# A change to a kernel

A Trainium2 kernel in raw Bass. Each change is traced through the code before it is run; then its result is given, and at the end why.

## The inputs

From the reference program:

~~~python
D_MODEL = 1024
BATCH = 1
SEQ = 256
DEPTH = 1
CHUNK = 64
CONV_DIM = D_MODEL
CONV_WIDTH = 31
GLA_HEADS = 4
GLA_DK = D_MODEL // 2
GLA_DV = D_MODEL
GLA_HK = GLA_DK // GLA_HEADS
GLA_HV = GLA_DV // GLA_HEADS
GATE_RANK = 16
GATE_TAU = 16.0
N_GROUPS = 8
EXPERTS_PER_GROUP = 8
N_EXPERTS = N_GROUPS * EXPERTS_PER_GROUP
TOP_K = 2
D_EXPERT = D_MODEL // 2
MOE_BLOCK = 128
LN_EPS = 1e-5
RMS_EPS = 1e-6
DEEPNORM_ALPHA = (2.0 * DEPTH) ** 0.25
DEEPNORM_BETA = (8.0 * DEPTH) ** -0.25
IN_SPLITS = (CONV_DIM, CONV_DIM, GLA_DK, GLA_DK, GLA_DV, GLA_DV, GATE_RANK, D_MODEL, D_MODEL)
D_IN_PROJ = sum(IN_SPLITS)
N_BRANCH = 4
BRANCH_W = D_MODEL // N_BRANCH
NEG_BIG = -1e30
LOG_FLOOR = 1e-30
HG_HEADS = 4
HG_DK = 128
HG_DV = BRANCH_W // HG_HEADS
POOL_WINDOWS = (2, 4, 8, 16)
POOL_GROUP = BRANCH_W // len(POOL_WINDOWS)
SA_HEADS = 4
SA_DH = BRANCH_W // SA_HEADS
IDX_HEADS = 8
IDX_DH = 64
TOPK_MAX = 256
Q_BLOCK = 128
N_MEM = 256
MEM_HEADS = 4
N_IN = sum(SPLIT_SIZES)
def setup_inputs(seed=0):
    out = dict(first_inputs(seed))
    for name, value in second_inputs(seed + 1).items():
        if name != "x":
            out[name + "_2"] = value
    return out
def setup_inputs(seed=0):
    import zlib
    import numpy as np
    out = dict(_drawn_inputs(seed))
    spreads = {}
    factors = {'b_in': 2.784,
     'conv_b': 3.034,
     'conv_ln_b': 4.501,
     'b_conv_out': 3.788,
     'b_gate_up': 2.757,
     'gla_norm_g': 2.8,
     'b_router_group': 5.668,
     'b_router_expert': 5.751,
     'norm_mem_2': 4.41}
    for name, (base, spread) in spreads.items():
        noise = np.random.default_rng([zlib.crc32(name.encode()), seed]).standard_normal(out[name].shape)
        drawn = base * np.exp(spread * noise) if base else spread * noise
        out[name] = __import__('jax').numpy.asarray(drawn.astype(out[name].dtype))
    for name, factor in factors.items():
        out[name] = (out[name] * factor).astype(out[name].dtype)
    return out
~~~

## The kernel

This version passes the check below. Parts that the changes do not touch are left out, as marked.

~~~python
from contextlib import ExitStack
import numpy as np
import concourse.bass as bass
from concourse import mybir
F32 = mybir.dt.float32
F32R = mybir.dt.float32r
I32 = mybir.dt.int32
ALU = mybir.AluOpType
ACT = mybir.ActivationFunctionType
AX = mybir.AxisListType.X
P = 128
T = 256
TT = T // P
D = 1024
DT = D // P
CHUNK = 64
NC = T // CHUNK
CW = 31
PAD = CW - 1
GH = 4
GDK, GDV, RANK = 512, 1024, 16
NG, EPG, NE = 8, 8, 64
DE = 512
ET = DE // P
SLOTS = 32
# ... lines 26 to 43 left out
O_A, O_G, O_Q, O_K, O_V, O_R, O_F = 0, 1024, 2048, 2560, 3072, 4096, 5120
O_GA, O_GB = 5136, 6160
Z_HQ, Z_HF, Z_HI, Z_PZ, Z_SK, Z_IQ3 = 0, 512, 1024, 1536, 2048, 2560
N_IN2 = 3016
VEC_SIZES = dict(b_a=8, b_g=8, b_q=4, b_r=8, b_f=1, b_ga=8, b_gb=8, conv_w=8 * CW, conv_b=8, cln_g=8,
                 cln_b=8, b_co=8, gla_g=8, b_out=8, ln1_g=8, ln1_b=8, ln2_g=8, ln2_b=8, lb=4,
# ... lines 50 to 98 left out
class Banks:
    def __init__(self, sem, name):
        self.full = [sem(f"{name}_full{b}") for b in range(8)]
        self.free = [sem(f"{name}_free{b}") for b in range(8)]
        self.uses, self.place, self.turn = [0] * 8, {}, 0
    def take(self, pe, group):
        b = self.turn % 8
        self.turn += 1
# ... lines 107 to 109 left out
        self.place[group] = (b, self.uses[b])
        return b
    def wait_full(self, eng, group):
        b, n = self.place[group]
        eng.wait_ge(self.full[b], n)
        return b
    def wait_read(self, eng, group):
        b, n = self.place[group]
        eng.wait_ge(self.free[b], n)
    def free_of(self, group):
        return self.free[self.place[group][0]]
class Ring:
    def __init__(self, sem, name, slabs, slots, first=0):
        self.slots, self.first = slots, first
# ... lines 124 to 127 left out
        for i, s in enumerate(slabs):
            before = self.count[slabs[i - slots]] if i >= slots else 0
            self.count[s] = before + 16 * (2 if s.startswith("br") else 0 if s == "a0" else 1)
# ... lines 131 to 133 left out
    def slot(self, slab):
        return (self.first + self.index[slab]) % self.slots
# ... lines 136 to 142 left out
class Line:
    def __init__(self, eng):
        self.eng, self.count = eng, {}
    def done(self, ins, sem):
        ins.then_inc(sem, 1)
        self.count[sem.name] = self.count.get(sem.name, 0) + 1
        self.eng.wait_ge(sem, self.count[sem.name])
# ... lines 150 to 157 stand in the diff
IN_COLS = dict(a0=O_A, a1=O_A + 512, g0=O_G, g1=O_G + 512, k=O_K, q=O_Q, v0=O_V, v1=O_V + 512,
               r0=O_R, r1=O_R + 512, ga0=O_GA, ga1=O_GA + 512, gb0=O_GB, gb1=O_GB + 512)
class Chip:
    def __init__(self, nc, ctx, d):
        self.nc, self.ctx, self.d = nc, ctx, d
        self.names, self.lines = {}, {}
        sb = lambda name, cols, dt=F32: ctx.enter_context(nc.sbuf_tensor(name, [P, cols], dt))
        with nc.sbuf_tensor("shared", [P, SHARED_COLS], F32) as self.shared:
            pass
        self.parts_of = sb("parts", SHARED_COLS, F32R)
        self.ring = sb("ring", RING2 * SLOT_COLS)
        self.arena = sb("arena", 4 * 2048)
# ... lines 170 to 176 stand in the diff
        self.banks1 = self.banks2 = Banks(self.sem, "bank")
        self.ring1 = Ring(self.sem, "ring1", SLABS1, RING2, first=RING1_FIRST)
        self.ring2 = Ring(self.sem, "ring2", SLABS2, RING2, first=RING2_FIRST)
    def sem(self, name):
        if name not in self.names:
            self.names[name] = self.ctx.enter_context(self.nc.semaphore(name))
        return self.names[name]
    def line(self, name, eng):
        return self.lines.setdefault(name, Line(eng))
    def A(self, slot, cols=2048, at=0):
        if slot >= 4:
            a = (slot - 4) * 2048 + at
            return self.shared[:, a:a + cols]
        return self.arena[:, slot * 2048 + at:slot * 2048 + at + cols]
    def parts(self, slot, cols=2048, at=0):
        a = (slot - 4) * 2048 + at
        return self.parts_of[:, a:a + cols]
    def ring_cols(self, at, cols):
        if at >= RING2 * SLOT_COLS:
            a = at - RING2 * SLOT_COLS + 8 * 2048
            return self.shared[:, a:a + cols]
        return self.ring[:, at:at + cols]
    def tiles(self, slot, n, w=T, at=0):
        return self.A(slot, n * w, at).rearrange("p (k t) -> p k t", k=n)
    def c(self, name):
        a, n = CON[name]
        return self.con[:, a:a + n]
# ... lines 204 to 206 left out
    def v(self, name, i=0, n=1):
        a = VEC[name][0] + i
        return self.vec[:, a:a + n]
    def row(self, name, at=0, n=None):
        a, m = ROW[name]
        return self.rowbuf[32:33, a + at:a + at + (m if n is None else n)]
    def w_gate_up(self):
        return self.rowbuf[0:RANK + 1, 0:GDK]
    def f_low(self, rows=RANK):
# ... lines 216 to 221 stand in the diff
        return self.ring_cols(slot * SLOT_COLS, SLOT_COLS).rearrange("p (k n) -> p k n", k=k)
def pe_group(K, pe, banks, group, weights, acts, out=(slice(0, P), slice(0, T)), bias=None):
    b = banks.take(pe, group)
    o = K.psum[out[0], b, out[1]]
    n = len(weights)
    for k in range(n):
        m = pe.matmul(o, weights[k], acts[k], start=(k == 0), stop=(k == n - 1 and bias is None))
    if bias is not None:
        m = pe.matmul(o, K.con[32:33, CON["ones"][0]:CON["ones"][0] + P], bias, start=False, stop=True)
    m.then_inc(banks.full[b], 1)
def pe_slab_tiles(K, pe, banks, ring, slab, groups, acts, first=0, last=True):
    w = K.slab(ring.wait_landed(pe, slab))
    for m, group in enumerate(groups):
        c = (first + m) * P
        pe_group(K, pe, banks, group, [w[:, k, c:c + P] for k in range(DT)], [acts[:, k, :] for k in range(DT)])
    if last:
        ring.last_group[slab] = groups[-1]
def pe_mean_by_tile(K, pe, banks, group, x, sem):
    b = banks.take(pe, group)
    for j in range(DT):
        pe.wait_ge(K.sem(sem), j + 1)
        m = pe.matmul(K.psum[:, b, 0:T], K.c("j1024"), x[:, j, :], start=(j == 0), stop=(j == DT - 1))
    m.then_inc(banks.full[b], 1)
def act_squares(K, line, out, x, wanted, sem):
    for m in range(DT):
        line.eng.wait_ge(K.sem(wanted), m + 1)
        line.done(line.eng.activation(out[:, m, :], x[:, m, :], ACT.Square), K.sem(sem))
def act_affine(K, line, out, x, gain, shift, wanted, sem):
    for m in range(DT):
        line.eng.wait_ge(K.sem(wanted), m + 1)
        line.done(line.eng.activation(out[:, m, :], x[:, m, :], ACT.Identity, bias=K.v(shift, m), scale=K.v(gain, m)),
                  K.sem(sem))
def dve_centre(K, line, banks, group, x, sem):
    b = banks.wait_full(line.eng, group)
    for m in range(DT):
        ins = line.eng.tensor_tensor(x[:, m, :], x[:, m, :], K.psum[:, b, 0:T], ALU.subtract)
        if m < DT - 1:
            line.done(ins, K.sem(sem))
        else:
            line.read(ins, banks, group)
            line.eng.sem_inc(K.sem(sem), 1)
# ... lines 263 to 266 left out
def act_std(K, line, banks, group, out, eps):
    b = banks.wait_full(line.eng, group)
    line.read(line.eng.activation(out, K.psum[:, b, 0:T], ACT.Sqrt, bias=K.c(eps)), banks, group)
def dve_rstd(K, line, banks, group, out):
    banks.wait_read(line.eng, group)
    line.done(line.eng.reciprocal(out, out), K.sem("reciprocals"))
def wide(ap, n):
    p, w = ap.shape
    return ap.unsqueeze(1).to_broadcast([p, n, w])
# ... lines 276 to 288 stand in the diff
        k = 2 if self.SLABS[n // 4] in self.ROWS else DT
        return self.K.parts(12 + n % self.BUFS, 1024, 1024 * low).rearrange("p (k n) -> p k n", k=k)
    def source(self, eng, n):
        slab, i = self.SLABS[n // 4], n % 4
        w = self.K.slab(self.K.ring1.wait_landed(eng, slab))
        return w[:, 2 * i:2 * i + 2, :] if slab in self.ROWS else w[:, :, i * P:(i + 1) * P]
    def wait_read(self, eng, n):
        slab, i = self.SLABS[n // 4], n % 4
        if slab not in self.ROWS:
            name = slab[:-1] if slab[-1] in "01" else slab
            self.K.banks1.wait_full(eng, f"{name}{i + (4 if slab[-1] == '1' else 0)}")
        elif i == 3:
            self.K.banks1.wait_full(eng, f"{slab}_{TT - 1}")
        else:
            eng.wait_ge(self.K.sem("rows_read"), 3 * self.ROWS.index(slab) + i + 1)
    def high(self, L, n):
        src = self.source(L.eng, n)
        if n >= self.BUFS:
            self.wait_read(L.eng, n - self.BUFS)
        L.done(L.eng.activation(self.part(n, 0), src, ACT.Copy), self.K.sem("in_high"))
    def low(self, L, n):
# ... lines 310 to 321 stand in the diff
    tiles = lambda name, a, n: [f"{name}{m}" for m in range(a, a + n)]
    q = K.tiles(5, GH)
    k = K.tiles(5, TT, GDK, GH * T)
    v = K.tiles(6, TT, GDV)
    la = K.tiles(10, TT, GDK)
    kdec = K.tiles(10, TT, GDK, TT * GDK)
    state = K.tiles(2, GH, 256, 1024)
    pe.wait_ge(S("x_in"), 16)
    w = K.slab(R.slot("a0"))
    for m in range(4):
        pe.wait_ge(S(f"first_in{m}"), 16)
# ... lines 333 to 340 stand in the diff
            for j in range(DT):
                ins = three_passes(pe, K.psum[:, b, 0:T], [split.part(n, i)[:, j, :] for i in range(2)],
                                   [p[:, j, :] for p in split.x], j == 0, j == DT - 1)
            ins.then_inc(B.full[b], 1)
    pe.wait_ge(S("x_low"), DT)
    for slab, name, a in (("g0", "g", 0), ("a1", "a", 4), ("g1", "g", 4)):
        slab_tiles(slab, name, a)
    pe.wait_ge(S("params_in"), 80)
    wf = K.wf[:, :].rearrange("p (k r) -> p k r", k=DT)
    pe_group(K, pe, B, "f", [wf[:, j, :] for j in range(DT)], [x[:, j, :] for j in range(DT)],
             out=(slice(0, RANK), slice(0, T)))
    def rows(slab, name, bias):
        banks = [B.take(pe, f"{name}_{t}") for t in range(TT)]
        for t in range(TT):
            pe.matmul(K.psum[:, banks[t], :], K.con[32:33, CON["ones"][0]:CON["ones"][0] + P], bias,
                      start=True, stop=False)
        for i in range(4):
            n = split.unit(slab) + i
            split.wait_low(pe, n)
            w = split.part(n, 0), split.part(n, 1)
            for t in range(TT):
                for j in range(2):
                    xt = [p[:, 2 * i + j, t * P:(t + 1) * P] for p in split.x]
                    ins = three_passes(pe, K.psum[:, banks[t], :], xt, [p[:, j, :] for p in w], False, i == 3 and j == 1)
                if i == 3:
                    ins.then_inc(B.full[banks[t]], 1)
            if i < 3:
# ... lines 368 to 382 stand in the diff
    b = B.take(pe, "chunk_sum")
    for h in range(GH):
        for t in range(TT):
# ... lines 386 to 399 stand in the diff
        for pair in range(2):
            b = B.take(pe, f"kv{c}_{pair}")
            for h in (2 * pair, 2 * pair + 1):
# ... lines 403 to 410 stand in the diff
                m = pe.matmul(K.psum[:, b, (2 * h + half) * CHUNK:(2 * h + half + 1) * CHUNK],
# ... lines 412 to 429 stand in the diff
        w = K.slab(R.wait_landed(pe, f"wo{s}"))
        for m in range(4):
            b = B.take(pe, f"wo{4 * s + m}")
            for j in range(DT):
                if s == m == 0:
                    pe.wait_ge(S("merged1"), j + 1)
                ins = pe.matmul(K.psum[:, b, 0:T], w[:, j, m * P:(m + 1) * P], m8[:, j, :], start=(j == 0),
                                stop=(j == DT - 1))
            ins.then_inc(B.full[b], 1)
        R.last_group[f"wo{s}"] = f"wo{4 * s + 3}"
        pe.drain().then_inc(S(f"moe_read{4 + s}"), 1)
    pe_mean_by_tile(K, pe, B, "ln1_mean", K.tiles(1, DT), "pre_ln1")
    pe_mean_by_tile(K, pe, B, "ln1_var", K.tiles(3, DT), "ln1_squares")
def block1_act(K, act):
    B, S, L = K.banks1, K.sem, K.line("act", act)
    ps = K.psum
    sg = K.tiles(4, DT)
    def evac(group, out, func, bias=0.0, scale=1.0, rows=slice(0, P), cols=slice(0, T)):
        b = B.wait_full(act, group)
        L.read(act.activation(out, ps[rows, b, cols], func, bias=bias, scale=scale), B, group)
    split, x = InSplit(K), K.tiles(0, DT)
    act.wait_ge(S("x_in"), 16)
    for m in range(DT):
        L.done(act.activation(split.x[0][:, m, :], x[:, m, :], ACT.Copy), S("x_high"))
    act.wait_ge(S("params_in"), 80)
    k, v, q = K.tiles(5, TT, GDK, GH * T), K.tiles(6, TT, GDV), K.tiles(5, GH)
    soft = K.tiles(10, TT, GDK)
    logit = K.tiles(10, TT, GDK, TT * GDK)
    def softplus(t):
        evac(f"z_{t}", logit[:, t, :], ACT.Copy, cols=slice(0, 512))
        L.done(act.activation(soft[:, t, :], logit[:, t, :], ACT.Abs), S("soft_steps"))
        L.done(act.activation(soft[:, t, :], soft[:, t, :], ACT.Exp, scale=-1.0), S("soft_steps"))
        L.done(act.activation(soft[:, t, :], soft[:, t, :], ACT.Ln, bias=1.0), S("soft"))
    def outputs(slab, i):
        if slab in ("g0", "g1"):
            m = i + 4 * int(slab[1])
            evac(f"g{m}", sg[:, m, :], ACT.Sigmoid, bias=K.v("b_g", m))
        elif slab == "k":
            if i == 0:
                act.wait_ge(S("ones_row"), 1)
                evac("f", K.f_low(), ACT.Identity, bias=K.vec[0:RANK, VEC["b_f"][0]:VEC["b_f"][0] + 1],
                     rows=slice(0, RANK))
            if i == 3:
# ... lines 473 to 479 stand in the diff
                softplus(i)
            if i == 3:
                for t in range(TT):
                    evac(f"v{n}_{t}", v[:, t, 512 * n:512 * n + 512], ACT.Copy, cols=slice(0, 512))
        elif slab in ("r0", "r1"):
            m = i + 4 * int(slab[1])
            evac(f"r{m}", K.tiles(7, DT)[:, m, :], ACT.Silu, bias=K.v("b_r", m))
# ... lines 487 to 521 stand in the diff
    act_squares(K, L, K.tiles(3, DT), h1, "ln1_centred", "ln1_squares")
    act_std(K, L, B, "ln1_var", K.rstd(0), "ln_eps")
    act_affine(K, L, K.tiles(0, DT), h1, "ln1_g", "ln1_b", "ln1_scaled", "x1")
def block1_dve(K, dve):
    B, S, L = K.banks1, K.sem, K.line("dve", dve)
    ps = K.psum
    u = upad(K)
    L.done(dve.memset(K.f_low(RANK + 1), 1.0), S("ones_row"))
    L.done(dve.memset(u[:, :, 0:PAD], 0.0), S("pad"))
    sg = K.tiles(4, DT)
    split, x = InSplit(K), K.tiles(0, DT)
    dve.wait_ge(S("x_in"), 16)
    for m in range(DT):
        dve.wait_ge(S("x_high"), m + 1)
# ... lines 536 to 588 stand in the diff
            kv = ps[:, b, 256 * (h % 2):256 * (h % 2) + 256]
            if c == 0:
                ins = dve.tensor_copy(state[:, h, :], kv)
            else:
                B.wait_full(dve, f"o{c - 1}")
                ins = dve.scalar_tensor_tensor(state[:, h, :], state[:, h, :], dec[:, h, c:c + 1], kv,
                                               ALU.mult, ALU.add)
            if h % 2:
                L.read(ins, B, g)
# ... lines 598 to 626 stand in the diff
        L.done(dve.scalar_tensor_tensor(h1[:, m, :], x[:, m, :], ALPHA1, h1[:, m, :], ALU.mult, ALU.add), S("pre_ln1"))
    dve_centre(K, L, B, "ln1_mean", h1, "ln1_centred")
    dve_rstd(K, L, B, "ln1_var", K.rstd(0))
# ... lines 630 to 639 stand in the diff
    sp.dma_start(K.tiles(0, DT), by_tile(d["x"])).then_inc(S("x_in"), 16)
    w_in = by_tile(d["w_in"])
    split = InSplit(K)
    def load(slab):
        if slab in IN_COLS:
            src = w_in[:, :, IN_COLS[slab]:IN_COLS[slab] + 512]
        else:
            w = dict(co="w_conv_out", go="w_gla_out", wo="w_out")[slab[:2]]
            src = by_tile(d[w])[:, :, 512 * int(slab[2]):512 * int(slab[2]) + 512]
        i = R.index[slab] - R.slots
        before = SLABS1[i] if i >= 0 else None
        if before in InSplit.SLABS:
            split.wait_low(sp, split.unit(before) + 3)
        elif before:
            R.wait_free(sp, K.banks1, slab)
        sp.dma_start(K.slab(R.slot(slab)), src).then_inc(R.landed[R.slot(slab)], 16)
    for m in range(4):
        sp.dma_start(K.slab(R.slot("a0"))[:, :, m * P:(m + 1) * P], w_in[:, :, O_A + m * P:O_A + (m + 1) * P])\
          .then_inc(S(f"first_in{m}"), 16)
    load("g0")
    sp.dma_start(K.wf[:, :].rearrange("p (k r) -> p k r", k=DT), w_in[:, :, O_F:O_F + RANK]).then_inc(S("params_in"), 16)
    for slab in SLABS1[2:]:
        load(slab)
def load_params(K, eng):
    S, d = K.sem, K.d
# ... lines 665 to 692 left out
def moe_pe(K, pe):
    S, ps, B = K.sem, K.psum, K.banks1
# ... lines 695 to 720 left out
    with pe.Fori(0, rounds) as r:
        with pe.Fori(0, NQ) as q:
# ... lines 723 to 739 left out
            for w, bank in enumerate(MOE_BANK["up"]):
                for cut in range(CUTS):
# ... lines 742 to 750 left out
                    m.then_inc(S(f"moe_read{i % RSETS}"), 1)
# ... lines 752 to 757 left out
            for cut in range(CUTS):
# ... lines 759 to 768 left out
                m.then_inc(S(f"moe_read{i % RSETS}"), 1)
# ... lines 770 to 778 left out
    pe.drain().then_inc(S("moe_over"), 1)
# ... lines 780 to 782 left out
def moe_act(K, act):
    S, ps, B, L = K.sem, K.psum, K.banks1, K.line("act", act)
# ... lines 785 to 803 left out
        L.done(act.activation(mem, mem, ACT.Copy, scale=K.v("n_mem", m)), S("mem_scaled"))
    act.wait_ge(S("rounds_known"), 1)
    rounds = act.value_load(K.rounds_int[0:1, 0:1], min_val=1, max_val=ROUNDS)
    with act.Fori(0, rounds) as r:
        with act.Fori(0, NQ) as q:
            n = r * NQ + q
            act.wait_ge(S("sel_turned"), n + 1)
            act.activation(V.wsel_t, ps[:, MOE_BANK["turn_sel"], 0:T], ACT.Copy).then_inc(S("sel_saved"), 1)
            act.wait_ge(S("picked"), n * 2 + 2)
            act.activation(K.A(3, 512, 512), ps[:, MOE_BANK["pick"][1], :], ACT.Copy).then_inc(S("picked_act"), 1)
            act.wait_ge(S(f"moe_read{(CUTS - 1) % RSETS}"), n * 2 + 2)
            act.activation(V.hidden, ps[:, MOE_BANK["up"][0], :], ACT.Silu).then_inc(S("silu"), 1)
            act.wait_ge(S("h_turned"), n + 1)
            act.activation(K.A(4, DE, DE), ps[:, MOE_BANK["turn_h"], :], ACT.Copy).then_inc(S("h_saved"), 1)
            act.wait_ge(S(f"moe_read{(3 * CUTS - 1) % RSETS}"), n * 2 + 3)
            act.activation(K.A(4, 512, 1536), ps[:, MOE_BANK["down"][1], :], ACT.Copy).then_inc(S("y_act"), 1)
# ... lines 820 to 846 left out
def last(ap, n):
    p, a = ap.shape
    return ap.unsqueeze(2).to_broadcast([p, a, n])
def moe_dve(K, dve):
    S, ps, B, L = K.sem, K.psum, K.banks1, K.line("dve", dve)
# ... lines 852 to 868 left out
    dve.sem_inc(S("group_below"), 1)
# ... lines 870 to 879 left out
    dve.sem_inc(S("second_below"), 1)
    tt(V.chosen, W.oh1, W.oh2, ALU.add)
    dve.sem_inc(S("chosen"), 1)
# ... lines 883 to 898 left out
    dve.sem_inc(S("rounds_known"), 1)
# ... lines 900 to 904 left out
    for t in range(TT):
        for half in range(2):
            B.wait_read(dve, f"turn_x{t}_{half}")
    dve_rstd(K, L, B, "mem_ms", K.A(8, T))
    dve.sem_inc(S("mem_rstd"), 1)
    rounds = dve.value_load(K.rounds_int[0:1, 0:1], min_val=1, max_val=ROUNDS)
    by_slot = lambda ap: ap.rearrange("p (e s) -> p e s", e=QUAD)
    with dve.Fori(0, rounds) as r:
        with dve.Fori(0, NQ) as q:
            n = r * NQ + q
            for t in range(TT):
                dve.tensor_tensor(by_slot(V.sel[:, t, :]), wide(K.c("slot_iota"), QUAD),
                                  last(V.place[:, t, bass.ds(q * QUAD, QUAD)], SLOTS), ALU.is_equal)                   .then_inc(S("sel_built"), 1)
            dve.wait_ge(S("sel_built"), n * 4 + 2)
            for t in range(TT):
                dve.tensor_tensor(by_slot(V.wsel[:, t, :]), by_slot(V.sel[:, t, :]),
                                  last(V.weight[:, t, bass.ds(q * QUAD, QUAD)], SLOTS), ALU.mult)                   .then_inc(S("sel_built"), 1)
# ... lines 922 to 924 left out
            dve.wait_ge(S(f"moe_read{(2 * CUTS - 1) % RSETS}"), n * 2 + 3)
            dve.tensor_tensor(V.hidden, V.hidden, ps[:, MOE_BANK["up"][1], :], ALU.mult).then_inc(S("gated"), 1)
            dve.wait_ge(S(f"moe_read{(3 * CUTS - 1) % RSETS}"), n * 2 + 3)
            dve.tensor_copy(K.A(4, 512, 1024), ps[:, MOE_BANK["down"][0], :]).then_inc(S("y_dve"), 1)
            for j, bank in enumerate(MOE_BANK["put"]):
                dve.wait_ge(S("put"), n * 4 + j + 1)
                part = K.A(2, 512, 512 * j)
                dve.tensor_tensor(part, part, ps[:, bank, :], ALU.add).then_inc(S("total_added"), 1)
            dve.wait_ge(S("total_added"), n * 4 + 5)
        ins = dve.tensor_scalar(K.A(5, TT * NE, 576), K.A(5, TT * NE, 576), -float(SLOTS), None, ALU.add)
        ins.then_inc(S("round_moved"), 1)
# ... lines 936 to 945 left out
def moe_pool(K, pool):
    S = K.sem
# ... lines 948 to 950 left out
    pool.tensor_tensor(mem, mem, wide(K.A(8, T), DT), ALU.mult).then_inc(S("mem_normed"), 1)
def moe_sp(K, sp):
    S, d = K.sem, K.d
    w = {name: d[name].rearrange("e (p h k) n -> h p e (k n)", p=P, h=CUTS) for name in ("w1", "w3", "w2")}
    def load(i, first, wait):
        name, cut = SETS[i]
        sp.wait_ge(S(f"moe_read{i % RSETS}"), wait)
        sp.sem_inc(S("set_wanted"), 1)
# ... lines 959 to 972 left out
    sp.sem_inc(S("set_wanted"), 1)
GATES = 16
# ... lines 975 to 980 left out
        self.qf, self.key = half(2, 0), half(2, 1)
# ... lines 982 to 992 left out
        self.rstd = K.A(7, T, 1680)
        self.stat = lambda a, n: K.A(7, n, 1936 + a)
        self.mq, self.mk, self.mv, self.ya = (pair(8, i) for i in range(4))
        self.gate = [K.A(14 + i // DT, T, T * (i % DT)) for i in range(GATES)]
# ... lines 997 to 999 left out
        self.kdec = K.A(10, 1024).rearrange("p (t h k) -> p t h k", t=TT, h=HH)
# ... lines 1001 to 1005 left out
class Split:
    def __init__(self, K):
        self.K = K
# ... lines 1009 to 1016 left out
        K, R = self.K, self.K.ring2
# ... lines 1018 to 1024 left out
    def high(self, L, n):
        K, B, before = self.K, self.K.banks2, n - PART_BUFS
        src = self.source(L.eng, n)
        if before >= UNITS_UP:
            L.eng.wait_ge(K.sem("down_read"), before - UNITS_UP + 1)
        elif before >= 0:
            B.wait_full(L.eng, f"ff{before}")
        L.done(L.eng.activation(self.shaped(n, 0), src, ACT.Copy), K.sem("unit_high"))
    def low(self, L, n):
        K = self.K
        src = self.source(L.eng, n)
        L.eng.wait_ge(K.sem("unit_high"), n + 1)
        L.done(L.eng.tensor_tensor(self.shaped(n, 1), src, self.shaped(n, 0).bitcast(F32), ALU.subtract),
               K.sem("unit_low"))
def second_pe(K, pe):
    B, R, S, ps = K.banks2, K.ring2, K.sem, K.psum
# ... lines 1041 to 1055 left out
    for m in range(4):
        b = B.take(pe, f"hq{m}")
        for k in range(DT):
            if m == 0:
                pe.wait_ge(S("u"), k + 1)
            ins = pe.matmul(ps[:, b, 0:T], w[:, k, m * P:(m + 1) * P], x[:, k, :], start=(k == 0), stop=(k == DT - 1))
        ins.then_inc(B.full[b], 1)
# ... lines 1063 to 1111 left out
        R.last_group[slab] = f"br{i}_{DT - 1}"
# ... lines 1113 to 1170 left out
    pe.wait_ge(S("hstate"), NC - 1)
# ... lines 1172 to 1231 left out
    for f in range(FT):
# ... lines 1233 to 1235 left out
        for m in range(DT):
            if f == 0:
                down.append(B.take(pe, f"dn{m}"))
            ins = three_passes(pe, ps[:, down[m], 0:T], [sp.part(n, i)[:, m * P:(m + 1) * P] for i in range(2)],
                               [p[:, f, :] for p in sp.hidden], f == 0, f == FT - 1)
            if f == FT - 1:
                ins.then_inc(B.full[down[m]], 1)
            elif m == DT - 1:
                ins.then_inc(S("down_read"), 1)
    pe_mean_by_tile(K, pe, B, "last_ms", K.tiles(3, DT), "last_squares")
def second_act(K, act):
    B, S, ps, L = K.banks2, K.sem, K.psum, K.line("act", act)
    V = Views2(K)
    def evac(group, out, func=ACT.Copy, bias=0.0, scale=1.0, rows=slice(0, P), cols=slice(0, T), sem=None):
        b = B.wait_full(act, group)
        L.read(act.activation(out, ps[rows, b, cols], func, bias=bias, scale=scale), B, group)
    def squares(out, src, sem):
        L.done(act.activation(out, src, ACT.Square), S(sem))
# ... lines 1254 to 1373 left out
def second_dve(K, dve):
    B, S, ps, L = K.banks2, K.sem, K.psum, K.line("dve", dve)
# ... lines 1376 to 1390 left out
    dve.sem_inc(S("lb_below"), 1)
# ... lines 1392 to 1396 left out
    for h in range(HH):
        B.wait_read(dve, f"hf{h}")
        sg = V.logf[:, h, :]
# ... lines 1400 to 1403 left out
    dve.sem_inc(S("forget"), 1)
    for h in range(HH):
        B.wait_read(dve, f"hq{h}")
    dve.sem_inc(S("decayed"), 2)
    def softmax(name, masked):
        mx = V.stat(8, 2 * AH)
        for h in range(AH):
# ... lines 1411 to 1420 left out
            dve.sem_inc(S(f"{name}_below"), 1)
# ... lines 1422 to 1428 left out
    def merge(i):
        for m in range(DT):
            gate = V.gate[count[0] % GATES]
            B.wait_read(dve, f"gate{i}_{m}")
            b = B.wait_full(dve, f"br{i}_{m}")
# ... lines 1434 to 1437 left out
            dve.sem_inc(S("merged"), 1)
# ... lines 1439 to 1465 left out
    def keep_largest():
# ... lines 1467 to 1476 left out
        dve.sem_inc(S("kept"), 1)
# ... lines 1478 to 1483 left out
    def decay_level(n):
# ... lines 1485 to 1489 left out
        dve.sem_inc(S("level_below"), 1)
# ... lines 1491 to 1511 left out
    dve.sem_inc(S("att_done"), 1)
# ... lines 1513 to 1515 left out
    dve.sem_inc(S("end_below"), 1)
    dve.wait_ge(S("end_exp"), 1)
    tt(K.A(5, 1024), K.A(2, 1024, 1024), d_all, ALU.mult)
    dve.sem_inc(S("keys_end"), 1)
# ... lines 1520 to 1523 left out
    for c in range(NC - 1):
        b = B.wait_full(dve, f"hkv{c}")
        for h in range(HH):
            kv = ps[:, b, h * HDV:(h + 1) * HDV]
            out = V.state[:, c, h, :]
            if c == 0:
                ins = dve.tensor_copy(out, kv)
            else:
                ins = dve.scalar_tensor_tensor(out, V.state[:, c - 1, h, :], whole[:, h, c, CHUNK - 1:CHUNK], kv,
# ... lines 1533 to 1537 left out
        dve.sem_inc(S("hstate"), 1)
# ... lines 1539 to 1551 left out
    def add_normed(z, group, gain, sem):
        dve_rstd(K, L, B, group, V.rstd)
        for m in range(DT):
            stt(z[:, m, :], z[:, m, :], K.v(gain, m), V.rstd, ALU.mult, ALU.mult)
            tt(V.h[:, m, :], V.h[:, m, :], z[:, m, :], ALU.add, S(sem))
# ... lines 1557 to 1569 left out
    for n in range(PART_BUFS, UNITS):
        sp.low(L, n)
        f = n - PART_BUFS - FT
        if 0 <= f < FT:
# ... lines 1574 to 1577 left out
            dve.sem_inc(S("hidden"), 1)
# ... lines 1579 to 1593 left out
    S, R, B, d = K.sem, K.ring2, K.banks2, K.d
    by_tile = lambda w: w.rearrange("(k p) n -> p k n", p=P)
    def load(slab, src, k=DT):
# ... lines 1597 to 1609 left out
        slab = f"br{first}{first + 2}"
# ... lines 1611 to 1634 left out
def host_arrays(inputs):
# ... lines 1636 to 1640 left out
    packed = dict(b_a=col(b[O_A:O_A + D]), b_g=col(b[O_G:O_G + D]), b_q=col(b[O_Q:O_Q + GDK]),
                  b_r=col(b[O_R:O_R + D]), b_f=f[:, None], b_ga=col(b[O_GA:O_GA + D]), b_gb=col(b[O_GB:O_GB + D]),
                  conv_w=a["conv_w"][0].reshape(CW, DT, P).transpose(2, 1, 0).reshape(P, DT * CW),
                  conv_b=col(a["conv_b"]), cln_g=col(a["conv_ln_g"]), cln_b=col(a["conv_ln_b"]),
                  b_co=col(a["b_conv_out"]), gla_g=col(a["gla_norm_g"]), b_out=col(a["b_out"]),
# ... lines 1646 to 1652 left out
    out = {
        "x": np.ascontiguousarray(a["x"][0].T), "mem": np.ascontiguousarray(a["mem_2"][0].T),
        "vecs": np.ascontiguousarray(np.concatenate([packed[n] for n in VEC_SIZES], 1)),
        "rows": np.concatenate([b[O_K:O_K + GDK], b[O_V:O_V + GDV],
# ... lines 1657 to 1668 left out
def two_blocks(nc, d, out):
    with ExitStack() as ctx:
        K = Chip(nc, ctx, d)
        block = ctx.enter_context(nc.Block())
        @block.tensor
        def _(pe):
# ... lines 1675 to 1678 left out
        def _(act):
            load_params(K, act)
            block1_act(K, act)
            moe_act(K, act)
            second_act(K, act)
        @block.vector
        def _(dve):
            block1_dve(K, dve)
            moe_dve(K, dve)
# ... lines 1688 to 1694 stand in the diff
            block1_sp(K, sp)
            sp.wait_ge(K.sem("o_squares"), 1)
            sp.dma_start(moe_views(K).w_router, d["w_router"].rearrange("(k p) n -> p k n", p=P))\
              .then_inc(K.sem("router_in"), 16)
            sp.wait_ge(K.sem("gla_in"), 1)
            sp.dma_start(K.A(11, NCON2), d["consts2"]).then_inc(K.sem("second_in"), 16)
# ... lines 1701 to 1703 left out
            for half in range(2):
                k = slice(DT // 2 * half, DT // 2 * (half + 1))
# ... lines 1706 to 1720 left out
~~~

## The check

Each version is built for the chip and then run in the instruction-level simulator with its race detector on. The run must end, and the outputs must be finite and agree with the reference within bounds. A version can fail by a data race, a semaphore race, a deadlock, NaN or inf, wrong values, a read of memory that it has not written, or a refusal by the build. The simulator fills memory that was never written with NaN and refuses most reads of bytes that still belong to an earlier tile.

## Change 1, to the kernel above

~~~diff
--- before.py
+++ after.py
@@ -150,8 +150,8 @@
     def read(self, ins, banks, group):
         ins.then_inc(banks.free_of(group), 1)
         banks.wait_read(self.eng, group)
-SLABS1 = ["a0", "g0", "a1", "g1", "k", "q", "v0", "v1", "r0", "r1", "ga0", "ga1", "gb0", "gb1",
-          "co0", "co1", "go0", "go1", "wo0", "wo1"]
+SLABS1 = ["a0", "g0", "a1", "g1", "k", "v0", "v1", "q", "r0", "r1", "ga0", "ga1", "gb0", "gb1",
+          "go0", "go1", "co0", "co1", "wo0", "wo1"]
 SLABS2 = (["mem", "z0", "z1", "z2", "z3", "z4", "z5", "gate1_0", "gate1_1", "gate3_0", "gate3_1", "br13",
            "gate0_0", "gate0_1", "gate2_0", "br02", "gate2_1", "o0", "o1"]
           + [f"ff{i}" for i in range(11)] + [f"dn{i}" for i in range(6)])
@@ -170,7 +170,7 @@
         self.con = sb("con", NCON)
         self.vec = sb("vec", NVEC)
         self.wf = sb("wf", DT * RANK)
-        self.small = sb("small", GH * NC)
+        self.small = sb("small", GH * NC + GH)
         self.rowbuf = sb("rowbuf", DT * T)
         self.rounds_int = sb("rounds_int", 1, I32)
         self.psum = ctx.enter_context(nc.psum_tensor("psum", [P, 8, 512], F32))
@@ -216,6 +216,8 @@
         return self.rowbuf[0:rows, GDK:GDK + T]
     def chunk_decay(self):
         return self.small[:, 0:GH * NC]
+    def q_bias(self):
+        return self.small[:, GH * NC:GH * NC + GH]
     def rstd(self, i):
         return self.A(2, T, 1024 if i == 3 else 240 + T * i)
     def slab(self, slot, k=DT):
@@ -276,13 +278,13 @@
 def upad(K):
     return K.arena[:, 2048:2048 + DT * (T + PAD)].rearrange("p (k t) -> p k t", k=DT)
 class InSplit:
-    SLABS = ["g0", "a1", "g1", "k", "q", "v0", "v1", "r0", "r1", "ga0", "ga1", "gb0"]
+    SLABS = ["g0", "a1", "g1", "k", "v0", "v1", "q", "r0", "r1", "ga0", "ga1"]
     ROWS = ("k", "v0", "v1")
     BUFS = 3
     def __init__(self, K):
         self.K = K
         self.x = [K.parts(s).rearrange("p (k t) -> p k t", k=DT) for s in (11, 15)]
-        self.units, self.units_dve = 4 * len(self.SLABS), 12
+        self.units = 4 * len(self.SLABS)
     def unit(self, slab):
         return 4 * self.SLABS.index(slab)
     def part(self, n, low):
@@ -310,12 +312,9 @@
         src = self.source(L.eng, n)
         L.eng.wait_ge(self.K.sem("in_high"), n + 1)
         L.done(L.eng.tensor_tensor(self.part(n, 1), src, self.part(n, 0).bitcast(F32), ALU.subtract),
-               self.K.sem("in_low_dve" if n < self.units_dve else "in_low_pool"))
+               self.K.sem("in_low"))
     def wait_low(self, eng, n):
-        if n < self.units_dve:
-            eng.wait_ge(self.K.sem("in_low_dve"), n + 1)
-        else:
-            eng.wait_ge(self.K.sem("in_low_pool"), n + 1 - self.units_dve)
+        eng.wait_ge(self.K.sem("in_low"), n + 1)
 def block1_pe(K, pe):
     B, R, S = K.banks1, K.ring1, K.sem
     x = K.tiles(0, DT)
@@ -333,8 +332,8 @@
         pe_group(K, pe, B, f"a{m}", [w[:, j, m * P:(m + 1) * P] for j in range(DT)], [x[:, j, :] for j in range(DT)])
     R.last_group["a0"] = "a3"
     split = InSplit(K)
-    def slab_tiles(slab, name, a):
-        for m in range(4):
+    def slab_tiles(slab, name, a, some=range(4)):
+        for m in some:
             n = split.unit(slab) + m
             b = B.take(pe, f"{name}{a + m}")
             split.wait_low(pe, n)
@@ -368,15 +367,12 @@
                 ins.then_inc(S("rows_read"), 1)
     row = K.row
     rows("k", "k", row("b_k"))
-    slab_tiles("q", "q", 0)
     B.wait_read(pe, "f")
     for t in range(TT):
         pe_group(K, pe, B, f"z_{t}", [K.f_low(RANK + 1)[:, t * P:(t + 1) * P]], [K.w_gate_up()],
                  out=(slice(0, P), slice(0, 512)))
     rows("v0", "v0", row("b_v", 0, 512))
     rows("v1", "v1", row("b_v", 512, 512))
-    for slab, name, a in (("r0", "r", 0), ("r1", "r", 4), ("ga0", "ga", 0), ("ga1", "ga", 4)):
-        slab_tiles(slab, name, a)
     pe.wait_ge(S("log_decay"), TT)
     for t in range(TT):
         pe_group(K, pe, B, f"later_{t}", [K.c("after")], [la[:, t, :]], out=(slice(0, P), slice(0, 512)))
@@ -386,14 +382,7 @@
             o = K.psum[:, b, h * NC + 2 * t:h * NC + 2 * t + 2]
             m = pe.matmul(o, la[:, t, h * P:(h + 1) * P], K.c("chunk_of"), start=True, stop=True)
     m.then_inc(B.full[b], 1)
-    pe.wait_ge(S("conv_sum"), 1)
-    conv, squares = K.tiles(3, DT), K.tiles(1, DT)
-    pe_group(K, pe, B, "conv_mean", [K.c("j1024")] * DT, [conv[:, j, :] for j in range(DT)])
-    slab_tiles("gb0", "gb", 0)
-    for i in (2, 3):
-        pe.drain().then_inc(S(f"moe_read{i}"), 1)
-    pe.wait_ge(S("conv_squares"), 1)
-    pe_group(K, pe, B, "conv_var", [K.c("j1024")] * DT, [squares[:, j, :] for j in range(DT)])
+    slab_tiles("q", "q", 0)
     pe.wait_ge(S("keys_decayed"), 1)
     for c in range(NC):
         t, r = c // 2, slice(CHUNK * (c % 2), CHUNK * (c % 2) + CHUNK)
@@ -403,8 +392,11 @@
                 m = pe.matmul(K.psum[:, b, 256 * (h % 2):256 * (h % 2) + 256], kdec[r, t, h * P:(h + 1) * P],
                               v[r, t, 256 * h:256 * h + 256], start=True, stop=True)
             m.then_inc(B.full[b], 1)
-        pe_slab_tiles(K, pe, B, R, "gb1", [f"gb{4 + c}"], x, first=c)
+        slab_tiles(f"r{c // 2}", "r", 4 * (c // 2), range(2 * (c % 2), 2 * (c % 2) + 2))
         pe.wait_ge(S("state"), c + 1)
+        if c == 0:
+            for h in range(GH):
+                B.wait_read(pe, f"q{h}")
         b = B.take(pe, f"o{c}")
         for h in range(GH):
             for half in range(2):
@@ -412,18 +404,31 @@
                               state[:, h, half * P:(half + 1) * P], q[:, h, c * CHUNK:(c + 1) * CHUNK],
                               start=True, stop=True)
         m.then_inc(B.full[b], 1)
-    pe.wait_ge(S("conv_act"), DT)
-    cu = K.tiles(4, DT)
-    pe_slab_tiles(K, pe, B, R, "co0", tiles("co", 0, 4), cu)
+    slab_tiles("ga0", "ga", 0, range(3))
     pe.wait_ge(S("o_squares"), 1)
     sq = K.tiles(10, DT)
     for h in range(GH):
         pe_group(K, pe, B, f"o_ms{h}", [K.c("j256")] * 2, [sq[:, 2 * h, :], sq[:, 2 * h + 1, :]])
-    pe_slab_tiles(K, pe, B, R, "co1", tiles("co", 4, 4), cu)
+    slab_tiles("ga0", "ga", 0, range(3, 4))
+    slab_tiles("ga1", "ga", 4)
+    for i in (2, 3):
+        pe.drain().then_inc(S(f"moe_read{i}"), 1)
+    for s in range(2):
+        pe_slab_tiles(K, pe, B, R, f"gb{s}", tiles("gb", 4 * s, 4), x)
     pe.wait_ge(S("gla_in"), 1)
     y = K.tiles(7, DT)
+    pe_slab_tiles(K, pe, B, R, "go0", tiles("go", 0, 4), y)
+    pe.wait_ge(S("conv_sum"), 1)
+    conv, squares = K.tiles(3, DT), K.tiles(1, DT)
+    pe_group(K, pe, B, "conv_mean", [K.c("j1024")] * DT, [conv[:, j, :] for j in range(DT)])
+    pe_slab_tiles(K, pe, B, R, "go1", tiles("go", 4, 2), y, last=False)
+    pe.wait_ge(S("conv_squares"), 1)
+    pe_group(K, pe, B, "conv_var", [K.c("j1024")] * DT, [squares[:, j, :] for j in range(DT)])
+    pe_slab_tiles(K, pe, B, R, "go1", tiles("go", 6, 2), y, first=2)
+    pe.wait_ge(S("conv_act"), DT)
+    cu = K.tiles(4, DT)
     for s in range(2):
-        pe_slab_tiles(K, pe, B, R, f"go{s}", tiles("go", 4 * s, 4), y)
+        pe_slab_tiles(K, pe, B, R, f"co{s}", tiles("co", 4 * s, 4), cu)
         pe.drain().then_inc(S(f"moe_read{s}"), 1)
     m8 = K.tiles(8, DT)
     for s in range(2):
@@ -473,7 +478,9 @@
                 for t in range(TT):
                     evac(f"k_{t}", k[:, t, :], ACT.Copy, cols=slice(0, 512))
         elif slab == "q":
-            evac(f"q{i}", q[:, i, :], ACT.Identity, bias=K.v("b_q", i))
+            if i == 0:
+                act.wait_ge(S("q_bias"), 1)
+            evac(f"q{i}", q[:, i, :], ACT.Identity, bias=K.q_bias()[:, i:i + 1], scale=float(P) ** -0.5)
         elif slab in ("v0", "v1"):
             n = int(slab[1])
             if n == 0 and i < TT:
@@ -487,35 +494,38 @@
         elif slab in ("ga0", "ga1"):
             m = i + 4 * int(slab[2])
             evac(f"ga{m}", K.tiles(8, DT)[:, m, :], ACT.Sigmoid, bias=K.v("b_ga", m))
-    for n in range(split.units - 1):
-        split.high(L, n)
+    kdec, o = K.tiles(10, TT, GDK, TT * GDK), K.tiles(4, DT)
+    def later():
+        for t in range(TT):
+            evac(f"later_{t}", kdec[:, t, :], ACT.Exp, scale=1.0 / 16.0, cols=slice(0, 512))
+        evac("chunk_sum", K.chunk_decay(), ACT.Exp, scale=1.0 / 16.0, cols=slice(0, GH * NC))
+    for n in range(split.units + split.BUFS):
+        if n < split.units:
+            split.high(L, n)
         done = n - split.BUFS
-        if done >= 0:
-            outputs(InSplit.SLABS[done // 4], done % 4)
-    kdec = K.tiles(10, TT, GDK, TT * GDK)
-    for t in range(TT):
-        evac(f"later_{t}", kdec[:, t, :], ACT.Exp, scale=1.0 / 16.0, cols=slice(0, 512))
-    evac("chunk_sum", K.chunk_decay(), ACT.Exp, scale=1.0 / 16.0, cols=slice(0, GH * NC))
-    split.high(L, split.units - 1)
+        if done < 0:
+            continue
+        slab, i = InSplit.SLABS[done // 4], done % 4
+        outputs(slab, i)
+        if slab == "v1" and i == 3:
+            later()
+        elif slab in ("r0", "r1") and i % 2:
+            c = 2 * int(slab[1]) + i // 2
+            evac(f"o{c}", o[:, :, c * CHUNK:(c + 1) * CHUNK], ACT.Copy, cols=slice(0, 512))
+            if c == NC - 1:
+                L.done(act.activation(K.A(10), K.A(4), ACT.Square), S("o_squares"))
+        elif slab == "ga0" and i == 2:
+            for h in range(GH):
+                act_std(K, L, B, f"o_ms{h}", K.rstd(h), "rms_eps")
+    for m in range(DT):
+        evac(f"gb{m}", K.tiles(9, DT)[:, m, :], ACT.Sigmoid, bias=K.v("b_gb", m))
     act.wait_ge(S("conv_centred"), 1)
     L.done(act.activation(K.A(1), K.A(3), ACT.Square), S("conv_squares"))
-    def gate_b(m):
-        evac(f"gb{m}", K.tiles(9, DT)[:, m, :], ACT.Sigmoid, bias=K.v("b_gb", m))
-    for m in range(4):
-        gate_b(m)
     act_std(K, L, B, "conv_var", K.rstd(0), "ln_eps")
-    o = K.tiles(11, DT)
-    for c in range(NC):
-        gate_b(4 + c)
-        evac(f"o{c}", o[:, :, c * CHUNK:(c + 1) * CHUNK], ACT.Copy, cols=slice(0, 512))
-        if c == 1:
-            act.wait_ge(S("conv_normed"), 1)
-            for m in range(DT):
-                L.done(act.activation(K.tiles(4, DT)[:, m, :], K.tiles(3, DT)[:, m, :], ACT.Silu,
-                                      bias=K.v("cln_b", m), scale=K.v("cln_g", m)), S("conv_act"))
-    L.done(act.activation(K.A(10), K.A(11), ACT.Square), S("o_squares"))
-    for h in range(GH):
-        act_std(K, L, B, f"o_ms{h}", K.rstd(h), "rms_eps")
+    act.wait_ge(S("conv_normed"), 1)
+    for m in range(DT):
+        L.done(act.activation(K.tiles(4, DT)[:, m, :], K.tiles(3, DT)[:, m, :], ACT.Silu,
+                              bias=K.v("cln_b", m), scale=K.v("cln_g", m)), S("conv_act"))
     h1 = K.tiles(1, DT)
     for m in range(DT):
         evac(f"wo{m}", h1[:, m, :], ACT.Identity, bias=K.v("b_out", m))
@@ -536,53 +546,48 @@
         L.done(dve.tensor_tensor(split.x[1][:, m, :], x[:, m, :], split.x[0][:, m, :].bitcast(F32), ALU.subtract),
                S("x_low"))
     dve.wait_ge(S("params_in"), 80)
-    for n in range(split.units_dve + split.BUFS):
-        if n < split.units_dve:
-            split.low(L, n)
-        slab, i = InSplit.SLABS[(n - split.BUFS) // 4], (n - split.BUFS) % 4
-        if n >= split.BUFS and slab in ("g0", "g1"):
-            m = i + 4 * int(slab[1])
-            b = B.wait_full(dve, f"a{m}")
-            B.wait_read(dve, f"g{m}")
-            L.read(dve.scalar_tensor_tensor(u[:, m, PAD:PAD + T], ps[:, b, 0:T], K.v("b_a", m), sg[:, m, :],
-                                            ALU.add, ALU.mult), B, f"a{m}")
+    L.done(dve.tensor_scalar(K.q_bias(), K.v("b_q", 0, GH), float(P) ** -0.5, None, ALU.mult), S("q_bias"))
     conv = K.tiles(3, DT)
     cw = K.v("conv_w", 0, DT * CW).rearrange("p (k w) -> p k w", k=DT)
-    taps = S("taps")
-    for m in range(DT):
-        dve.tensor_scalar(conv[:, m, :], u[:, m, 0:T], cw[:, m, 0:1], K.v("conv_b", m), ALU.mult, ALU.add)\
-           .then_inc(taps, 1)
-    with dve.Fori(1, CW) as w:
-        for m in range(DT):
-            dve.wait_ge(taps, (w - 1) * DT + m + 1)
-            dve.scalar_tensor_tensor(conv[:, m, :], u[:, m, bass.ds(w, T)], cw[:, m, bass.ds(w, 1)], conv[:, m, :],
-                                     ALU.mult, ALU.add).then_inc(taps, 1)
-    dve.wait_ge(taps, CW * DT)
-    dve.sem_inc(S("conv_sum"), 1)
+    taps, tap, after, turn = S("taps"), [0] * DT, [0] * DT, [0]
+    def some_taps(tiles, n):
+        for _ in range(n):
+            left = [m for m in tiles if tap[m] < CW]
+            if not left:
+                return
+            m = min(left, key=lambda m: (tap[m], m))
+            w = tap[m]
+            if w == 0:
+                ins = dve.tensor_scalar(conv[:, m, :], u[:, m, 0:T], cw[:, m, 0:1], K.v("conv_b", m), ALU.mult, ALU.add)
+            else:
+                dve.wait_ge(taps, after[m])
+                ins = dve.scalar_tensor_tensor(conv[:, m, :], u[:, m, w:w + T], cw[:, m, w:w + 1], conv[:, m, :],
+                                               ALU.mult, ALU.add)
+            ins.then_inc(taps, 1)
+            turn[0] += 1
+            tap[m], after[m] = w + 1, turn[0]
+    def gate(m):
+        b = B.wait_full(dve, f"a{m}")
+        B.wait_read(dve, f"g{m}")
+        L.read(dve.scalar_tensor_tensor(u[:, m, PAD:PAD + T], ps[:, b, 0:T], K.v("b_a", m), sg[:, m, :],
+                                        ALU.add, ALU.mult), B, f"a{m}")
     soft = K.tiles(10, TT, GDK)
     logit = K.tiles(10, TT, GDK, TT * GDK)
-    dve.wait_ge(S("soft"), TT)
-    for t in range(TT):
+    def log_decay(t):
+        dve.wait_ge(S("soft"), t + 1)
         L.done(dve.scalar_tensor_tensor(soft[:, t, :], logit[:, t, :], 0.0, soft[:, t, :], ALU.min, ALU.subtract),
                S("log_decay"))
-    q = K.A(5, GH * T)
-    for h in range(GH):
-        B.wait_read(dve, f"q{h}")
-    L.done(dve.tensor_scalar(q, q, float(P) ** -0.5, None, ALU.mult), S("q_scaled"))
-    def centre(x, group, sem):
-        b = B.wait_full(dve, group)
-        L.read(dve.tensor_tensor(x, x, wide(ps[:, b, 0:T], DT), ALU.subtract), B, group)
-        dve.sem_inc(sem, 1)
-    centre(conv, "conv_mean", S("conv_centred"))
-    kdec, k = K.A(10, 1024, 1024), K.A(5, 1024, GH * T)
-    for t in range(TT):
-        B.wait_read(dve, f"later_{t}")
-        B.wait_read(dve, f"k_{t}")
-    L.done(dve.tensor_tensor(kdec, kdec, k, ALU.mult), S("keys_decayed"))
+    def keys_decayed():
+        kdec, k = K.A(10, 1024, 1024), K.A(5, 1024, GH * T)
+        for t in range(TT):
+            B.wait_read(dve, f"later_{t}")
+            B.wait_read(dve, f"k_{t}")
+        L.done(dve.tensor_tensor(kdec, kdec, k, ALU.mult), S("keys_decayed"))
     state = K.tiles(2, GH, 256, 1024)
-    B.wait_read(dve, "chunk_sum")
     dec = K.chunk_decay().rearrange("p (h c) -> p h c", h=GH)
-    for c in range(NC):
+    def next_state(c):
+        if c == 0:
+            B.wait_read(dve, "chunk_sum")
         for h in range(GH):
             g = f"kv{c}_{h // 2}"
             b = B.wait_full(dve, g)
@@ -598,29 +603,62 @@
             else:
                 L.done(ins, S("dve_steps"))
         dve.sem_inc(S("state"), 1)
-        if c == 0:
-            r = K.rstd(0)
-            dve_rstd(K, L, B, "conv_var", r)
-            L.done(dve.tensor_tensor(conv, conv, wide(r, DT), ALU.mult), S("conv_normed"))
-    ga, gb, o = K.tiles(8, DT), K.tiles(9, DT), K.tiles(11, DT)
-    def gate_conv(m):
-        b = B.wait_full(dve, f"co{m}")
-        L.read(dve.scalar_tensor_tensor(ga[:, m, :], ps[:, b, 0:T], K.v("b_co", m), ga[:, m, :], ALU.add, ALU.mult),
-               B, f"co{m}")
-    for m in range(4):
-        gate_conv(m)
-    for h in range(GH):
+    o = K.tiles(4, DT)
+    def norm_head(h):
         dve_rstd(K, L, B, f"o_ms{h}", K.rstd(h))
         for m in (2 * h, 2 * h + 1):
             L.done(dve.scalar_tensor_tensor(o[:, m, :], o[:, m, :], K.v("gla_g", m), K.rstd(h), ALU.mult, ALU.mult),
                    S("dve_steps"))
-    L.done(dve.tensor_tensor(K.A(7), K.A(7), K.A(11), ALU.mult), S("gla_in"))
-    for m in range(4, DT):
+    for n in range(split.units):
+        split.low(L, n)
+        done = n - split.BUFS
+        pace = 4
+        if 0 <= done < 12:
+            pace = 0 if done < 4 else 2
+            if done < 4 or done >= 8:
+                gate(done if done < 4 else done - 4)
+        if n in (21, 22):
+            log_decay(n - 21)
+        elif n == 27:
+            keys_decayed()
+        elif n in (30, 32, 34, 36):
+            next_state((n - 30) // 2)
+            pace = 1
+        elif n in (40, 41):
+            norm_head(2 * (n - 40))
+            norm_head(2 * (n - 40) + 1)
+            pace = 0
+        some_taps(range(4) if done < 12 else range(DT), pace)
+    for m in range(DT):
+        B.wait_read(dve, f"r{m}")
+    L.done(dve.tensor_tensor(K.A(7), K.A(7), K.A(4), ALU.mult), S("gla_in"))
+    some_taps(range(DT), CW * DT)
+    dve.wait_ge(taps, CW * DT)
+    dve.sem_inc(S("conv_sum"), 1)
+    ga, gb = K.tiles(8, DT), K.tiles(9, DT)
+    def gate_gla(m):
+        b = B.wait_full(dve, f"go{m}")
+        B.wait_read(dve, f"gb{m}")
+        L.read(dve.tensor_tensor(gb[:, m, :], ps[:, b, 0:T], gb[:, m, :], ALU.mult), B, f"go{m}")
+    def gate_conv(m):
+        b = B.wait_full(dve, f"co{m}")
+        B.wait_read(dve, f"ga{m}")
+        L.read(dve.scalar_tensor_tensor(ga[:, m, :], ps[:, b, 0:T], K.v("b_co", m), ga[:, m, :], ALU.add, ALU.mult),
+               B, f"co{m}")
+        L.done(dve.tensor_tensor(ga[:, m, :], ga[:, m, :], gb[:, m, :], ALU.add), S("merged1"))
+    for m in range(4):
+        gate_gla(m)
+    b = B.wait_full(dve, "conv_mean")
+    L.read(dve.tensor_tensor(conv, conv, wide(ps[:, b, 0:T], DT), ALU.subtract), B, "conv_mean")
+    dve.sem_inc(S("conv_centred"), 1)
+    for m in (4, 5):
+        gate_gla(m)
+    dve_rstd(K, L, B, "conv_var", K.rstd(0))
+    L.done(dve.tensor_tensor(conv, conv, wide(K.rstd(0), DT), ALU.mult), S("conv_normed"))
+    for m in (6, 7):
+        gate_gla(m)
+    for m in range(DT):
         gate_conv(m)
-    for m in range(DT):
-        b = B.wait_full(dve, f"go{m}")
-        L.read(dve.tensor_tensor(gb[:, m, :], ps[:, b, 0:T], gb[:, m, :], ALU.mult), B, f"go{m}")
-        L.done(dve.tensor_tensor(ga[:, m, :], ga[:, m, :], gb[:, m, :], ALU.add), S("merged1"))
     x, h1 = K.tiles(0, DT), K.tiles(1, DT)
     for m in range(DT):
         B.wait_read(dve, f"wo{m}")
@@ -630,10 +668,6 @@
     for m in range(DT):
         L.done(dve.tensor_tensor(h1[:, m, :], h1[:, m, :], K.rstd(0), ALU.mult), S("ln1_scaled"))
     L.done(dve.memset(K.A(2), 0.0), S("total_added"))
-def block1_pool(K, pool):
-    split, L = InSplit(K), K.line("pool", pool)
-    for n in range(split.units_dve, split.units):
-        split.low(L, n)
 def block1_sp(K, sp):
     S, R, d = K.sem, K.ring1, K.d
     by_tile = lambda w: w.rearrange("(k p) n -> p k n", p=P)
@@ -1688,7 +1722,6 @@
             second_dve(K, dve)
         @block.gpsimd
         def _(pool):
-            block1_pool(K, pool)
             moe_pool(K, pool)
         @block.sync
         def _(sp):
~~~

### Trace

1. Hunks in order.
 - `SLABS1` puts q after v1 and go before co.
 - `small` gains GH columns, with `q_bias()` over them.
 - `InSplit.SLABS` drops gb0, leaving 11 slabs and 44 units. One semaphore, `in_low`, replaces two.
 - `block1_pe`: q moves after chunk_sum, r units are interleaved with the chunks, ga follows, gb becomes plain, go precedes co, and conv_mean/conv_var sit inside go.
 - `block1_act`: one loop with `later()`, `o` moved from slot 11 to slot 4, and Silu at the end.
 - `block1_dve`: one loop over units in which `some_taps`, `gate`, `log_decay`, `keys_decayed`, `next_state` and `norm_head` are placed by number.
 - `block1_pool` is removed.

2. Unit numbers: g0 0-3, a1 4-7, g1 8-11, k 12-15, v0 16-19, v1 20-23, q 24-27, r0 28-31, r1 32-35, ga0 36-39, ga1 40-43. `wait_read` needs `rows_read` at `3 * ROWS.index + i + 1`; PE still runs k, v0, v1 in that order. `in_low` now has a single incrementer, DVE, so unit n is low at value n+1.

3. Bank takes, round robin over 8: a0-a3 0-3, g0-g3 4-7, a4-a7 8-11, g4-g7 12-15, f 16, k 17-18, z 19-20, v0 21-22, v1 23-24, later 25-26, chunk_sum 27, q 28-31, kv0 32-33, r0/r1 34-35, o0 36. a4 reuses bank 0, which `gate(0)` frees at DVE n=3. That needs only g0 full and read, and ACT supplies the read after `high(3)`. No cycle here.

4. Could the chunk loop lock? For c=0, PE needs low(28), low(29), then `state` 1. DVE reaches `next_state(0)` at n=30; low(30) needs high(30), which needs q3 full, and PE issued q3 before kv0. ACT evacuates q3 at n=30 after that `high`, so PE's `B.wait_read(pe, f"q{h}")` is met. ACT evacuates o0 at n=32 and DVE has given state 1 at n=30. For c=3: `next_state(3)` at n=36 waits on kv3 and o2; kv3 takes banks 7 and 0, freed by r2 and r3 at ACT n=33 and 34. o3 is evacuated at n=38 after high(38), which needs r7 full. This closes.

5. Tail: DVE n=40 waits in `norm_head` for `o_ms` reads made at ACT n=41; high(41) needs only ga2 full, and PE issues ga2 before `o_squares`. go0 needs `gla_in`, which DVE issues after the loop; conv_mean needs `conv_sum`, issued before `gate_gla`. Banks 72-89 are freed by gb, then go, conv_mean and conv_var. No circular wait appears.

6. Slot 4: `sg`, then `o`, then `cu`. ACT writes o0 after o0 is full, hence after `state` 1 and all eight `gate` calls (the last at n=14). `cu` is written after `conv_normed`, which follows `gla_in` on DVE. Each reuse has a semaphore path.

7. Does the consts2 DMA into `K.A(11, NCON2)` hit `split.x[0]` while PE still reads it for ga1? `gla_in` alone would not order units 41-43. SP, however, first issues `load("wo1")`, which waits for the earlier slab of its ring slot. RING2's definition is not printed; for three to seven slots that slab is co0 back to gb0, each used by PE after ga1, and matmuls complete in program order as the Trainium skill's TensorE page states. The `w_router` address is left out, so nothing is concluded about it.

8. New operands: `q_bias()` is written by DVE under `q_bias` after `params_in`, and ACT waits on it before q0. ScalarE forms scale*in+bias, and the bias is already scaled by 128^-0.5, so q keeps its value. The growth is 16 bytes per partition.

9. Now the moved reads of `u`. Who writes `u` before the first tap? `dve.memset(u[:, :, 0:PAD], 0.0)` writes columns 0-29 of each tile only. Columns 30-285 of tile m are written by `gate(m)`. The old code began taps after the whole gating loop; that order is gone, so the loop must be run by hand.

10. n=0: `split.low(L, 0)`; `done = n - split.BUFS` = -3; `pace = 4`. The test `if 0 <= done < 12:` is false, so pace is not lowered and no gate runs. None of the `n in` branches matches. Then `some_taps(range(4) if done < 12 else range(DT), pace)` is called with tiles 0-3 and n=4. All `tap` entries are 0, so it emits four `dve.tensor_scalar(conv[:, m, :], u[:, m, 0:T], ...)` for m=0..3.

11. These read `u[:, m, 0:256]`, of which columns 30-255 have no writer yet. Could a wait inside `some_taps` hold them? With `w == 0` there is no wait, and later taps wait only on `taps`, DVE's own count. Could the bytes hold something else? `u` is arena columns 2048-4335, slots 1 and the start of 2. Block-1 writes on the printed lines before this are x in slot 0, parts in slots 11-15 and the pad memset. `load_params` is left out, but nothing printed puts data in slot 1 so early.

12. n=1 (done -2) and n=2 (done -1) do the same: taps w=1 and w=2 of tiles 0-3, reading columns 1-257 at most. The first gate, `gate(0)`, is at n=3. From there pace is 0 for done 0-3, so the intent to hold taps back until tiles 0-3 are gated is visible, yet the three trips before it fall to the default 4. By n=2 twelve taps have consumed unwritten bytes, and their results stay in `conv` because `tap[m]` is 3 and those taps are never repeated.

13. Later taps: tiles 4-7 become eligible at done 12 (n=15), after `gate(7)` at n=14, so those are sound. The fault is confined to tiles 0-3, and it is on every schedule, since it is fixed when the program is unrolled.

14. Weighing: bank order, semaphores and slot reuse close on the printed lines. The certain fault is on DVE's first trip: tap 0 of tile 0 reads arena columns 2078-2303 before any write. Memory there is filled with NaN, so NaN in `conv` would follow, but the unwritten read comes first. The forecast is a failure by reading memory never written.

Verdict before the run: it reads memory that it has not written, or goes out of bounds (chance of passing: 4 in 100).

### Result

The version read memory that it had not written, or went out of bounds.

~~~text
RuntimeError: Attempt to read data for sbuf tensor arena (id: 9) accessed memory that's partially uninitialized
~~~

## Trying a fix

Steps 10 to 12 found this fault: the message's `arena` is the tensor holding `u`, and the partially uninitialized read is tap 0's columns 0-255, where only 0-29 were set. Taps must stay at zero until `gate(0)` to `gate(3)` have run, so `pace` must be 0 for negative `done`.

~~~diff
--- before.py
+++ after.py
@@ -613,5 +613,5 @@
         split.low(L, n)
         done = n - split.BUFS
-        pace = 4
+        pace = 4 if done >= 0 else 0
         if 0 <= done < 12:
             pace = 0 if done < 4 else 2
~~~

Trips 0 to 2 now emit no tap, and trips 3 to 6 already had pace 0, so the first taps follow `gate(3)` at n=7. Tiles 4-7 still start at n=15, after `gate(7)`. The twelve deferred taps are made up by `some_taps(range(DT), CW * DT)`, so the count stays 248 and no space is added. The remaining risk is a second fault in the reordered tail or its slot reuse, which the early stop hid. Chance of passing: 83 in 100.

The patched version passed the check.

The pass confirms that the early taps were the fault and that no second fault stopped the check; the patched version was not run on a chip. The patch is a cure: the final `some_taps` call makes up the deferred taps. It gives up only the pace of 4 in trips 0 to 2. The try's "until `gate(0)` to `gate(3)` have run" is too strong: tile m's taps need only `gate(m)`.

## Why change 1 failed

The rule is the check's own: a version can fail by a read of memory that it has not written, and these taps may read `u` only after it was written. Before the change the gating loop ended before the first tap, all in one DVE program, and `L.read` waited for each gate's completion, so program order with those waits protected these reads. Unrolling fixes the new order, and no wait could supply the missing writes. A chip would be harmed too: the early taps are never redone, so `conv` keeps sums of whatever the bytes held (not run).

The trace in hindsight. The forecast was right. Step 10 decided it, with steps 9, 11 and 12 giving the columns and the twelve taps. One false detail: step 11 says "Block-1 writes on the printed lines before this are x in slot 0, parts in slots 11-15 and the pad memset"; `K.f_low(RANK + 1)`, `K.q_bias()`, `wf` and the ring loads are written too, though none is in the arena bytes of `u`. The result shows that the left-out `load_params` does not fill all of those bytes before the taps. Step 7 rested on the unprinted `RING2`. The patched version leaves the lines of steps 2 to 8 as they are, so their doubts are settled for the check.

To carry over. When work is interleaved into a software-pipelined loop, run the warm-up trips with negative indices by hand: a default set before a range test applies to them, and here it started consumers before the first producer.
